# A change to a kernel

A Trainium2 kernel in Tile. Each change is traced through the code before it is run; then its result is given, and at the end why.

## The reference

~~~python
import jax, jax.numpy as jnp
from jax import lax
import numpy as np
D_MODEL = 1024
BATCH = 1
SEQ = 256
DEPTH = 2
D_MIX = D_MODEL
SB_WIDTH = D_MIX // 2
CONV_WIDTH = D_MIX - SB_WIDTH
SB_HEAD_DIM = 64
SB_HEADS = SB_WIDTH // SB_HEAD_DIM
CONV_K = 3
Q_BLOCK = 128
D_FF = 7 * D_MODEL // 2
N_EXPERTS = 8
TOP_K = 2
D_PLE = 256
N_DENSE = (DEPTH + 1) // 2
N_MOE = DEPTH // 2
D_IN_PROJ = 3 * SB_WIDTH + 3 * CONV_WIDTH
EPS = 1e-6
kernel_name = "hybrid_stickbreak_shortconv_moe_ple"
def rmsnorm(x, g):
    xf = x.astype(jnp.float32)
    y = xf * lax.rsqrt(jnp.mean(xf * xf, axis=-1, keepdims=True) + EPS)
    return (y * g.astype(jnp.float32)).astype(x.dtype)
def stick_breaking_attention(q, k, v):
    bsz, nh, s_len, dh = q.shape
    dtype = q.dtype
    qf = q.astype(jnp.float32)
    kf = k.astype(jnp.float32)
    vf = v.astype(jnp.float32)
    scale = 1.0 / np.sqrt(dh).astype(np.float32)
    n_blocks = s_len // Q_BLOCK
    q_blocks = qf.reshape(bsz, nh, n_blocks, Q_BLOCK, dh).transpose(2, 0, 1, 3, 4)
    key_pos = jnp.arange(s_len)
    def one_block(args):
        q_blk, blk_idx = args
        z = jnp.einsum('bhqd,bhkd->bhqk', q_blk, kf) * scale
        q_pos = blk_idx * Q_BLOCK + jnp.arange(Q_BLOCK)
        causal = key_pos[None, :] < q_pos[:, None]
        log_beta = jax.nn.log_sigmoid(z)
        log_one_minus = jnp.where(causal, jax.nn.log_sigmoid(-z), 0.0)
        later = lax.cumsum(log_one_minus, axis=3, reverse=True) - log_one_minus
        weights = jnp.where(causal, jnp.exp(log_beta + later), 0.0)
        return jnp.einsum('bhqk,bhkd->bhqd', weights, vf)
    out = lax.map(one_block, (q_blocks, jnp.arange(n_blocks)))
    out = out.transpose(1, 2, 0, 3, 4).reshape(bsz, nh, s_len, dh)
    return out.astype(dtype)
def causal_depthwise_conv(u, w, bias):
    ch = u.shape[-1]
    rhs = w.reshape(CONV_K, 1, ch).astype(u.dtype)
    out = lax.conv_general_dilated(
        u, rhs, window_strides=(1,), padding=[(CONV_K - 1, 0)],
        dimension_numbers=('NWC', 'WIO', 'NWC'), feature_group_count=ch)
    return out + bias.astype(u.dtype)
def swiglu(x, w1, w3, w2):
    return (jax.nn.silu(x @ w1) * (x @ w3)) @ w2
def moe_swiglu(x, router_w, w1, w3, w2):
    bsz, s_len, d = x.shape
    xt = x.reshape(bsz * s_len, d)
    logits = (xt @ router_w).astype(jnp.float32)
    top_vals, top_idx = lax.top_k(logits, TOP_K)
    gates = jax.nn.softmax(top_vals, axis=-1)
    combine = jnp.sum(jax.nn.one_hot(top_idx, N_EXPERTS, dtype=jnp.float32)
                      * gates[..., None], axis=1).astype(x.dtype)
    out = jnp.zeros_like(xt)
    for e in range(N_EXPERTS):
        out = out + combine[:, e:e + 1] * swiglu(xt, w1[e], w3[e], w2[e])
    return out.reshape(bsz, s_len, d)
def setup_inputs(seed: int = 0) -> dict:
    key = jax.random.key(seed)
    ks = jax.random.split(key, 24)
    def nrm(k, shape, scale):
        return jax.random.normal(k, shape, jnp.float32) * scale
    def gain(k, shape):
        return 1.0 + 0.02 * jax.random.normal(k, shape, jnp.float32)
    return {
        "x": nrm(ks[0], (BATCH, SEQ, D_MODEL), 1.0),
        "p": nrm(ks[1], (DEPTH, BATCH, SEQ, D_PLE), 1.0),
        "mix_norm_g": gain(ks[2], (DEPTH, D_MODEL)),
        "w_in": nrm(ks[3], (DEPTH, D_MODEL, D_IN_PROJ), D_MODEL ** -0.5),
        "q_norm_g": gain(ks[4], (DEPTH, SB_HEAD_DIM)),
        "k_norm_g": gain(ks[5], (DEPTH, SB_HEAD_DIM)),
        "conv_w": nrm(ks[6], (DEPTH, CONV_K, CONV_WIDTH), CONV_K ** -0.5),
        "conv_b": nrm(ks[7], (DEPTH, CONV_WIDTH), 0.02),
        "attn_out_g": gain(ks[8], (DEPTH, SB_WIDTH)),
        "conv_out_g": gain(ks[9], (DEPTH, CONV_WIDTH)),
        "w_o": nrm(ks[10], (DEPTH, D_MIX, D_MODEL), D_MIX ** -0.5),
        "ffn_norm_g": gain(ks[11], (DEPTH, D_MODEL)),
        "dense_w1": nrm(ks[12], (N_DENSE, D_MODEL, D_FF), D_MODEL ** -0.5),
        "dense_w3": nrm(ks[13], (N_DENSE, D_MODEL, D_FF), D_MODEL ** -0.5),
        "dense_w2": nrm(ks[14], (N_DENSE, D_FF, D_MODEL), D_FF ** -0.5),
        "router_w": nrm(ks[15], (N_MOE, D_MODEL, N_EXPERTS), D_MODEL ** -0.5),
        "moe_w1": nrm(ks[16], (N_MOE, N_EXPERTS, D_MODEL, D_FF), D_MODEL ** -0.5),
        "moe_w3": nrm(ks[17], (N_MOE, N_EXPERTS, D_MODEL, D_FF), D_MODEL ** -0.5),
        "moe_w2": nrm(ks[18], (N_MOE, N_EXPERTS, D_FF, D_MODEL), D_FF ** -0.5),
        "ple_norm_g": gain(ks[19], (DEPTH, D_MODEL)),
        "ple_gate_w": nrm(ks[20], (DEPTH, D_MODEL, D_MODEL), D_MODEL ** -0.5),
        "ple_proj_w": nrm(ks[21], (DEPTH, D_PLE, D_MODEL), D_PLE ** -0.5),
    }
def reference(x, p, mix_norm_g, w_in, q_norm_g, k_norm_g, conv_w, conv_b,
              attn_out_g, conv_out_g, w_o, ffn_norm_g, dense_w1, dense_w3, dense_w2,
              router_w, moe_w1, moe_w3, moe_w2, ple_norm_g, ple_gate_w, ple_proj_w):
    bsz, s_len, _ = x.shape
    h = x
    for i in range(DEPTH):
        a = rmsnorm(h, mix_norm_g[i])
        proj = a @ w_in[i]
        q, k, v = (proj[..., 0:SB_WIDTH],
                   proj[..., SB_WIDTH:2 * SB_WIDTH],
                   proj[..., 2 * SB_WIDTH:3 * SB_WIDTH])
        off = 3 * SB_WIDTH
        u, c_gate, b_gate = (proj[..., off:off + CONV_WIDTH],
                             proj[..., off + CONV_WIDTH:off + 2 * CONV_WIDTH],
                             proj[..., off + 2 * CONV_WIDTH:off + 3 * CONV_WIDTH])
        def heads(t):
            return t.reshape(bsz, s_len, SB_HEADS, SB_HEAD_DIM).transpose(0, 2, 1, 3)
        qh = rmsnorm(heads(q), q_norm_g[i])
        kh = rmsnorm(heads(k), k_norm_g[i])
        vh = heads(v)
        attn = stick_breaking_attention(qh, kh, vh)
        attn = attn.transpose(0, 2, 1, 3).reshape(bsz, s_len, SB_WIDTH)
        conv = b_gate * causal_depthwise_conv(c_gate * u, conv_w[i], conv_b[i])
        mixed = jnp.concatenate([rmsnorm(attn, attn_out_g[i]),
                                 rmsnorm(conv, conv_out_g[i])], axis=-1)
        h = h + mixed @ w_o[i]
        f = rmsnorm(h, ffn_norm_g[i])
        if i % 2 == 0:
            j = i // 2
            h = h + swiglu(f, dense_w1[j], dense_w3[j], dense_w2[j])
        else:
            j = i // 2
            h = h + moe_swiglu(f, router_w[j], moe_w1[j], moe_w3[j], moe_w2[j])
        gate = jax.nn.sigmoid(rmsnorm(h, ple_norm_g[i]) @ ple_gate_w[i])
        h = h + gate * (p[i] @ ple_proj_w[i])
    return h
_drawn_inputs = setup_inputs
def setup_inputs(seed=0):
    import zlib
    import numpy as np
    out = dict(_drawn_inputs(seed))
    spreads = {}
    factors = {'q_norm_g': 3.925,
     'k_norm_g': 7.594,
     'attn_out_g': 2.98,
     'conv_out_g': 2.71,
     'ple_norm_g': 29.512,
     'ffn_norm_g': 3.111}
    for name, (base, spread) in spreads.items():
        noise = np.random.default_rng([zlib.crc32(name.encode()), seed]).standard_normal(out[name].shape)
        drawn = base * np.exp(spread * noise) if base else spread * noise
        out[name] = __import__('jax').numpy.asarray(drawn.astype(out[name].dtype))
    for name, factor in factors.items():
        out[name] = (out[name] * factor).astype(out[name].dtype)
    return out
~~~

## The kernel

This version passes the check below. Parts that the changes do not touch are left out, as marked.

~~~python
from contextlib import ExitStack
import concourse.bass as bass
import concourse.tile as tile
from concourse import mybir
from concourse._compat import with_exitstack
F32 = mybir.dt.float32
BF16 = mybir.dt.bfloat16
F32R = mybir.dt.float32r
I32 = mybir.dt.int32
AF = mybir.ActivationFunctionType
ALU = mybir.AluOpType
AX = mybir.AxisListType
PSUM = bass.MemoryType.PSUM
P = 128
D = 1024
S = 256
NT = S // P
KD = D // P
NE = 8
NH = 8
DH = 64
NB = 7
AHEAD = 3
EPS = 1e-6
G_MIX, G_FFN, G_PLE = 0, 16, 32
G_ATT, G_CONV = 48, 56
C_W, C_B = 64, 88
G_Q, G_K = 96, 98
ROUTER = 100
NPAR = 164
C_ID, C_LT, C_GT, C_ONE, C_IOTA, C_E = 0, 128, 256, 384, 512, 640
NCONST = 704
@with_exitstack
def trunk(ctx: ExitStack, tc: tile.TileContext, a, out):
    nc = tc.nc
    pool = lambda name, bufs=1, **k: ctx.enter_context(tc.tile_pool(name=name, bufs=bufs, **k))
# ... lines 37 to 42 left out
    junkp = pool("junkp", 1)
    acc = pool("acc", 4, space=PSUM)
    mm = pool("mm", 2, space=PSUM)
    tp = pool("tp", 2, space=PSUM)
    par = const.tile([P, NPAR], F32, name="par")
    nc.sync.dma_start(par, a["par"])
    cst = const.tile([P, NCONST], F32, name="cst")
# ... lines 50 to 55 left out
    mhalf = const.tile([P, 8], F32, name="mhalf")
    nc.vector.memset(mhalf, -0.5)
    gqk = const.tile([P, 2], F32, name="gqk")
    nc.vector.scalar_tensor_tensor(gqk, par[:, G_Q:G_Q + 2], 0.125, par[:, G_K:G_K + 2],
                                   op0=ALU.mult, op1=ALU.mult)
    h = [state.tile([P, D], F32, name=f"h{t}") for t in range(NT)]
    def load(src, w=2048):
        raw = rawp.tile([P, w], F32, tag="raw", name="raw")
        nc.sync.dma_start(raw, src)
        return raw
    def split(raw, w=2048, pieces=1):
        wh = wp.tile([P, w], F32R, tag="wh", name="wh")
        wl = wp.tile([P, w], F32R, tag="wl", name="wl")
        n = w // pieces
        for i in range(pieces):
            cs = slice(i * n, (i + 1) * n)
            nc.scalar.copy(wh[:, cs], raw[:, cs])
            nc.vector.tensor_sub(wl[:, cs], raw[:, cs], wh[:, cs].bitcast(F32))
        return wh, wl
    plan = []
    for l in range(2):
        plan += [(a["w_in"][l, j, hf], 512 if j < 3 else S) for j in range(6) for hf in range(2)]
        plan += [(a["w_o"][l, n, i], 512) for i in range(2) for n in range(2)]
        emb = [(a["w_p"][l], D)]
        if l == 1:
            plan += emb
        for e in range(1 if l == 0 else NE):
            up = [a[n] if l == 0 else a[n][e] for n in (("d_w1", "d_w3") if l == 0 else ("m_w1", "m_w3"))]
            dn = a["d_w2"] if l == 0 else a["m_w2"][e]
            plan += [[(w[b, hf], 512) for w in up for hf in range(2)] + [(dn[b, hf], D) for hf in range(2)]
                     for b in range(NB)]
        if l == 0:
            plan += emb
        plan += [(a["w_g"][l, n, hf], 512) for n in range(2) for hf in range(2)]
    flat = []
    late = []
    for i, x in enumerate(plan):
        if isinstance(x, list):
            flat += x[:4] + late
            late = x[4:]
            if i + 1 == len(plan) or not isinstance(plan[i + 1], list):
                flat += late
                late = []
        else:
            flat.append(x)
    plan = flat
    ready = []
    used = [0]
    def prepare(upto):
        while len(ready) < min(upto, len(plan)):
            src, n = plan[len(ready)]
            w = src.shape[-1]
            ready.append([x.rearrange("p (k n) -> p k n", n=n) for x in split(load(src, w), w)])
    def weights(src=None, n=None):
        if src is not None:
            return [x.rearrange("p (k n) -> p k n", n=n) for x in split(load(src))]
        i = used[0]
        used[0] += 1
        prepare(i + AHEAD)
        w, ready[i] = ready[i], None
        return w
    def mm3(ps, lh, ll, rh, rl, start, stop):
        nc.tensor.matmul(ps, ll, rh, start=start, stop=False)
        nc.tensor.matmul(ps, lh, rl, start=False, stop=False)
        nc.tensor.matmul(ps, lh, rh, start=False, stop=stop)
    def rstd(dst, ss, n):
        ms = small.tile(list(ss.shape), F32, tag="ms", name="ms")
        nc.vector.tensor_scalar(ms, ss, 1.0 / n, EPS, op0=ALU.mult, op1=ALU.add)
        nc.gpsimd.tensor_tensor(dst, ms, mhalf[:, 0:ss.shape[-1]], op=ALU.pow)
    class TokenRstd:
        def __init__(self):
            self.ss = small.tile([P, 2, NT], F32, tag="ss", name="ss")
            self.r = None
        def part(self, n):
            for t in range(NT):
                junk = junkp.tile([P, 512], BF16, tag="junk", name="junk")
                nc.scalar.activation(junk, h[t][:, n * 512:(n + 1) * 512], AF.Square,
                                     accum_out=self.ss[:, n, t:t + 1])
        def done(self):
            nc.vector.tensor_add(self.ss[:, 0, :], self.ss[:, 0, :], self.ss[:, 1, :])
            self.r = small.tile([P, NT], F32, tag="r", name="r")
            rstd(self.r, self.ss[:, 0, :], D)
    def scaled_split(dh, dl, src, g):
        nc.scalar.activation(dh, src, AF.Identity, scale=g)
        nc.vector.scalar_tensor_tensor(dl, src, g, dh.bitcast(F32), op0=ALU.mult, op1=ALU.subtract)
    def x_tiles():
        return (xp.tile([P, KD, S], F32R, tag="xh", name="xh"),
                xp.tile([P, KD, S], F32R, tag="xl", name="xl"))
    class Transposed:
        def __init__(self, g0):
            self.g0 = g0
            self.h, self.l = x_tiles()
            self.rs = TokenRstd()
        def step(self, k, pl=tp, tag="t"):
            pt = pl.tile([P, 512], F32, tag=tag, name="pt")
            for t in range(NT):
                for kk in range(2):
                    nc.tensor.transpose(pt[:, kk * S + t * P:kk * S + (t + 1) * P],
                                        h[t][:, (k + kk) * P:(k + kk + 1) * P], ident)
            for kk in range(2):
                scaled_split(self.h[:, k + kk, :], self.l[:, k + kk, :], pt[:, kk * S:(kk + 1) * S],
                             par[:, self.g0 + k + kk:self.g0 + k + kk + 1])
        def rest(self):
            self.step(4)
            self.step(6)
            self.rs.part(0)
            self.rs.part(1)
            self.rs.done()
    def run(chunks, between=()):
        between = dict(between)
        for i, c in enumerate(chunks):
            c()
            for f in between.get(i, ()):
                f()
    def gemm_tokens(xh, xl, k0s, pss, done, srcs=None):
        chunks = []
        held = {}
        def chunk(i, t):
            if t == 0:
                held[i] = weights(*((srcs[i], 512) if srcs is not None else ()))
            if i == 0 and t == 0:
                held["ps"] = pss()
            wh, wl = held[i]
            ts = slice(t * P, (t + 1) * P)
            for k in range(4):
                kk = k0s[i] + k
                mm3(held["ps"][t], xh[:, kk, ts], xl[:, kk, ts], wh[:, k, :], wl[:, k, :],
                    start=(i == 0 and k == 0), stop=(i == len(k0s) - 1 and k == 3))
            if i == len(k0s) - 1:
                done(t, held["ps"][t])
        for i in range(len(k0s)):
            for t in range(NT):
                chunks.append(lambda i=i, t=t: chunk(i, t))
        return chunks
    def banks(name, pl=acc, tag="acc"):
        return lambda: [pl.tile([P, 512], F32, tag=tag, name=name) for _ in range(NT)]
    def mixer(l, xt, after):
        with tc.tile_pool(name="att", bufs=2) as ap, tc.tile_pool(name="att1", bufs=1) as a1:
            if l == 0:
                xh, xl = x_tiles()
                rs = TokenRstd()
                raw = rawp.tile([P, 4, 512], F32, tag="raw", name="raw")
                xr = rawp.tile([P, KD, S], F32, tag="raw", name="xr")
                wh = wp.tile([P, 4, 512], F32R, tag="wh", name="wh")
                wl = wp.tile([P, 4, 512], F32R, tag="wl", name="wl")
                ready.append((wh, wl))
                src = plan[0][0].rearrange("p (k n) -> p k n", n=512)
                for k in range(0, 4, 2):
                    nc.sync.dma_start(xr[:, k:k + 2, :], a["xT"][:, k:k + 2, :])
                    nc.sync.dma_start(raw[:, k:k + 2, :], src[:, k:k + 2, :])
                nc.sync.dma_start(xr[:, 4:8, :], a["xT"][:, 4:8, :])
                for k in range(KD):
                    scaled_split(xh[:, k, :], xl[:, k, :], xr[:, k, :], par[:, G_MIX + k:G_MIX + k + 1])
                    if k < 4:
                        nc.scalar.copy(wh[:, k, :], raw[:, k, :])
                        nc.vector.tensor_sub(wl[:, k, :], raw[:, k, :], wh[:, k, :].bitcast(F32))
            else:
                xh, xl, rs = xt.h, xt.l, xt.rs
            qk = rawp.tile([P, 2, 4, S], F32, tag="raw", name="qk")
            qT, kT = qk[:, 0], qk[:, 1]
            v = a1.tile([P, NT, 512], F32, tag="v", name="v")
            qn = {}
            def tokens_in():
                for t in range(NT):
                    nc.sync.dma_start(h[t], a["x"][t])
                rs.part(0)
                rs.part(1)
                rs.done()
                nc.sync.dma_start(cst, a["cst"])
            def qkv_done(j):
                def done(t, ps):
                    rt = rs.r[:, t:t + 1]
                    if j == 2:
                        nc.scalar.activation(v[:, t, :], ps, AF.Identity, scale=rt)
                        return
                    sq = a1.tile([P, 512], F32, tag="sq", name="sq")
                    nc.scalar.activation(sq, ps, AF.Square, scale=rt)
                    s8 = small.tile([P, NH], F32, tag="s8", name="s8")
                    nc.vector.reduce_sum(s8, sq.rearrange("p (a d) -> p a d", d=DH), axis=AX.X)
                    r8 = small.tile([P, NH], F32, tag="r8", name="r8")
                    rstd(r8, s8, DH)
                    nc.vector.tensor_scalar(r8, r8, rt, None, op0=ALU.mult)
                    n = ap.tile([P, 512], F32, tag="qn", name="qn")
                    nc.vector.tensor_mul(n.rearrange("p (a d) -> p a d", d=DH),
                                         ps.rearrange("p (a d) -> p a d", d=DH),
                                         r8.rearrange("p (a o) -> p a o", o=1).broadcast_to([P, NH, DH]))
                    qn[j, t] = n
                return done
            def head_T(j, t):
                def go():
                    pt = tp.tile([P, 512], F32, tag="t", name="pt")
                    n = qn.pop((j, t))
                    for c in range(4):
                        nc.tensor.transpose(pt[:, c * P:(c + 1) * P], n[:, c * P:(c + 1) * P], ident)
                    pv = pt.rearrange("p (c q) -> p c q", q=P)
                    if j == 0:
                        nc.vector.tensor_copy(qT[:, :, t * P:(t + 1) * P], pv)
                    else:
                        nc.scalar.activation(kT[:, :, t * P:(t + 1) * P], pv, AF.Identity, scale=gqk[:, l:l + 1])
                return go
            rbc = a1.tile([P, S], F32, tag="rbc", name="rbc")
            r2bc = a1.tile([P, S], F32, tag="r2bc", name="r2bc")
            def spread():
                rb = a1.tile([P, NT, P], F32, tag="rb", name="rb")
                prb = tp.tile([P, 512], F32, tag="t", name="prb")
                for t in range(NT):
                    nc.vector.tensor_scalar(rb[:, t, :], ones, rs.r[:, t:t + 1], None, op0=ALU.mult)
                    nc.tensor.matmul(prb[:, t * P:(t + 1) * P], rb[:, t, :], ident, start=True, stop=True)
                nc.scalar.copy(rbc, prb[:, 0:S])
                nc.scalar.activation(r2bc, prb[:, 0:S], AF.Square)
            mh, ml = x_tiles()
            sqs = [a1.tile([P, S], F32, tag=f"sqs{i}", name="sqs") for i in range(2)]
            def mixed(i, k, src):
                gcol = (G_ATT, G_CONV)[i] + l * 4 + k
                scaled_split(mh[:, i * 4 + k, :], ml[:, i * 4 + k, :], src, par[:, gcol:gcol + 1])
                if k == 0:
                    nc.scalar.activation(sqs[i], src, AF.Square)
                else:
                    sq = ap.tile([P, S], F32, tag="sqk", name="sqk")
                    nc.scalar.activation(sq, src, AF.Square)
                    nc.gpsimd.tensor_add(sqs[i], sqs[i], sq)
            mask = lt.rearrange("p (o q) -> p o q", o=1).broadcast_to([P, 2, P])
            hd = {}
            def scores(i):
                hp, hs = i // 2, slice(i % 2 * DH, (i % 2 + 1) * DH)
                z = acc.tile([P, 512], F32, tag="acc", name="z")
# ... lines 282 to 284 left out
                tt = ap.tile([P, 384], F32, tag="tt", name="tt", bufs=4)
# ... lines 286 to 288 left out
                sp = ap.tile([P, 3, P], F32, tag="sp", name="sp", bufs=3)
# ... lines 290 to 292 left out
                lb = ap.tile([P, 384], F32, tag="lb", name="lb", bufs=3)
                nc.vector.scalar_tensor_tensor(lb, zz, 0.0, tt, op0=ALU.min, op1=ALU.subtract)
                hd[i] = (sp, lb)
            def weigh(i):
                sp, lb = hd[i]
                later = acc.tile([P, 512], F32, tag="acc", name="later")
                nc.tensor.matmul(later[:, 0:384], gt, sp.rearrange("p c q -> p (c q)"), start=True, stop=False)
                nc.tensor.matmul(later[:, P:S], ones, sp[:, 2, :], start=False, stop=True)
                nc.vector.tensor_sub(lb, lb, later[:, 0:384])
                w = ap.tile([P, 3, P], F32, tag="tt", name="w", bufs=4)
                nc.scalar.activation(w.rearrange("p c q -> p (c q)"), lb, AF.Exp)
                nc.gpsimd.tensor_mul(w[:, 0:3:2, :], w[:, 0:3:2, :], mask)
                hd[i] = w
            def values(i):
                hp, hs = i // 2, slice(i % 2 * DH, (i % 2 + 1) * DH)
                w = hd.pop(i)
                if i % 2 == 0:
                    hd["po"] = tp.tile([P, 512], F32, tag="t", name="po")
                po = hd["po"]
                hc = slice(i * DH, (i + 1) * DH)
                nc.tensor.matmul(po[hs, 0:S], v[:, 0, hc], w.rearrange("p c q -> p (c q)")[:, 0:S],
                                 start=True, stop=False)
                nc.tensor.matmul(po[hs, P:S], v[:, 1, hc], w[:, 2, :], start=False, stop=True)
                if i % 2 == 1:
                    mixed(0, hp, po[:, 0:S])
            g = a1.tile([P, 4, S + 2], F32, tag="g", name="g")
            nc.vector.memset(g[:, :, 0:2], 0.0)
            held = {}
            def conv_chunk(j, c):
# ... lines 322 to 324 left out
                ps = mm.tile([P, 512], F32, tag="mm", name="pu")
# ... lines 326 to 333 left out
                else:
                    bs = a1.tile([P, S], F32, tag="bs", name="bs")
                    nc.vector.tensor_mul(bs, ps[:, 0:S], rbc)
                    cv = ap.tile([P, S], F32, tag="cv", name="cv")
# ... lines 338 to 371 left out
            def part_rstd(i):
                pss_ = tp.tile([P, 512], F32, tag="t", name="pss")
                for t in range(NT):
                    nc.tensor.matmul(pss_[:, t:t + 1], sqs[i][:, t * P:(t + 1) * P], ones[:, 0:1],
                                     start=True, stop=True)
                rm[i] = small.tile([P, NT], F32, tag=f"rm{i}", name="rm")
                rstd(rm[i], pss_[:, 0:NT], 512)
                while wait:
                    wait.pop(0)()
            def out_done(i, n):
                def done(t, ps):
                    def add():
                        hn = h[t][:, n * 512:(n + 1) * 512]
                        nc.vector.scalar_tensor_tensor(hn, ps, rm[i][:, t:t + 1], hn, op0=ALU.mult, op1=ALU.add)
                    if rm[i] is None:
                        wait.append(add)
                    else:
                        add()
                return done
            part = lambda i, n: gemm_tokens(mh, ml, (i * 4,), banks("po"), out_done(i, n))
            (c0, c1), (c2, c3), (c4, c5), (c6, c7) = part(0, 0), part(0, 1), part(1, 0), part(1, 1)
            c0(); c1()
# ... lines 394 to 398 left out
            c6()
            nxt.step(0)
            c7()
            nxt.step(2)
            return nxt
    def hidden_T(m, fp):
        pt = tp.tile([P, 512], F32, tag="t", name="pt")
        for c in range(4):
            nc.tensor.transpose(pt[:, c * P:(c + 1) * P], m[:, c * P:(c + 1) * P], ident)
        th = fp.tile([P, 4, P], F32R, tag="th", name="th")
        tl = fp.tile([P, 4, P], F32R, tag="tl", name="tl")
        pv = pt.rearrange("p (c q) -> p c q", q=P)
        nc.scalar.copy(th, pv)
        nc.vector.tensor_sub(tl, pv, th.bitcast(F32))
        return th, tl
    def dense(l, xt):
        with tc.tile_pool(name="ffn", bufs=4) as fp:
            xh, xl = xt.h, xt.l
            accs = [[None] * 2 for _ in range(NT)]
            def down(b, hf, hts):
                wh, wl = weights()
                for n in range(2):
                    ns = slice(n * 512, (n + 1) * 512)
                    for t in range(NT):
                        if accs[t][n] is None:
                            accs[t][n] = acc.tile([P, 512], F32, tag="acc", name="y")
                        th, tl = hts[t]
                        for c in range(2):
                            mm3(accs[t][n], th[:, hf * 2 + c, :], tl[:, hf * 2 + c, :],
                                wh[:, c, ns], wl[:, c, ns],
                                start=(b == 0 and hf == 0 and c == 0),
                                stop=(b == NB - 1 and hf == 1 and c == 1))
            prev = None
            for b in range(NB):
                ss = {}
                ms = {}
                def gate_done(t, ps):
                    ss[t] = fp.tile([P, 512], F32, tag="s", name="s")
                    nc.scalar.activation(ss[t], ps, AF.Silu, scale=xt.rs.r[:, t:t + 1])
                def up_done(t, ps):
                    ms[t] = fp.tile([P, 512], F32, tag="m", name="m")
                    nc.vector.scalar_tensor_tensor(ms[t], ps, xt.rs.r[:, t:t + 1], ss[t],
                                                   op0=ALU.mult, op1=ALU.mult)
                c1 = gemm_tokens(xh, xl, (0, 4), banks("p1", mm, "mm"), gate_done)
                c3 = gemm_tokens(xh, xl, (0, 4), banks("p3", mm, "mm"), up_done)
                run(c1 + c3, {0: [xt.rest]} if b == 0 else ())
                if prev is not None:
                    down(b - 1, 0, prev)
                    nxt = [hidden_T(ms[0], fp)]
                    down(b - 1, 1, prev)
                    nxt.append(hidden_T(ms[1], fp))
                    prev = nxt
                else:
                    prev = [hidden_T(ms[t], fp) for t in range(NT)]
            down(NB - 1, 0, prev)
            down(NB - 1, 1, prev)
            for n in range(2):
                for t in range(NT):
                    hn = h[t][:, n * 512:(n + 1) * 512]
                    nc.vector.tensor_add(hn, hn, accs[t][n])
    class Route:
        def __init__(self, l):
            self.l = l
            self.rs = TokenRstd()
            self.hh = rawp.tile([P, NT, D], F32R, tag="raw", name="hh")
            self.hl = rawp.tile([P, NT, D], F32R, tag="raw", name="hl")
            self.hT = xp.tile([P, KD, S], F32, tag="xh", name="hT")
            self.lg = [mm.tile([P, 512], F32, tag="mm", name="plg") for _ in range(NT)]
            self.rg = const.tile([P, KD, NE], F32, tag="rg", name="rg")
# ... lines 468 to 470 left out
            self.bits = const.tile([P, 2, P], BF16, tag="bits", name="bits")
            nc.vector.tensor_copy(self.bits[:, 0, :], lt)
            nc.vector.tensor_copy(self.bits[:, 1, :], ones)
        def half(self, n, t):
            pt = tp.tile([P, 4, P], F32, tag="t", name="pt")
            for k in range(4):
                nc.tensor.transpose(pt[:, k, :], h[t][:, (n * 4 + k) * P:(n * 4 + k + 1) * P], ident)
            ts = slice(t * P, (t + 1) * P)
            nc.scalar.copy(self.hT[:, n * 4:n * 4 + 2, ts], pt[:, 0:2, :])
            nc.vector.tensor_copy(self.hT[:, n * 4 + 2:n * 4 + 4, ts], pt[:, 2:4, :])
        def step(self, k):
            self.half(0, k // 2)
        def logits(self, n, t):
            for k in range(n * 4, n * 4 + 4):
                nc.tensor.matmul(self.lg[t][:, 0:NE], self.hT[:, k, t * P:(t + 1) * P], self.rg[:, k, :],
                                 start=(k == 0), stop=(k == KD - 1))
        def parts(self, n):
            cs = slice(n * 512, (n + 1) * 512)
            for t in range(NT):
                nc.scalar.copy(self.hh[:, t, cs], h[t][:, cs])
                nc.vector.tensor_sub(self.hl[:, t, cs], h[t][:, cs], self.hh[:, t, cs].bitcast(F32))
        def choose(self, fill, mp, rp):
            self.mp, self.rp = mp, rp
            sh4 = [P, NT, NE, NE]
            lg = rp.tile([P, NT, NE], F32, tag="lg", name="lg")
            for t in range(NT):
                nc.vector.tensor_copy(lg[:, t, :], self.lg[t][:, 0:NE])
            own = lg.rearrange("p t (e o) -> p t e o", o=1).broadcast_to(sh4)
            oth = lg.rearrange("p t (o f) -> p t o f", o=1).broadcast_to(sh4)
            big = rp.tile(sh4, F32, tag="big", name="big")
            eq = rp.tile(sh4, F32, tag="eq", name="eq")
            nc.vector.tensor_tensor(eq, oth, own, op=ALU.is_equal)
            nc.vector.tensor_tensor(big, oth, own, op=ALU.is_gt)
            eqf = eq.rearrange("p t e f -> p t (e f)")
            nc.vector.tensor_mul(eqf, eqf, cst[:, C_E:C_E + 64].rearrange("p (o x) -> p o x", o=1)
                                 .broadcast_to([P, NT, 64]))
            nc.vector.tensor_add(big, big, eq)
            rank = rp.tile([P, NT, NE], F32, tag="rank", name="rank")
            nc.vector.reduce_sum(rank, big, axis=AX.X)
            sel = mp.tile([P, NT, NE], F32, tag="sel", name="sel")
            selb = rp.tile([P, NT, NE], BF16, tag="selb", name="selb")
            nc.vector.tensor_single_scalar(selb, rank, 1.5, op=ALU.is_lt)
            nc.vector.tensor_single_scalar(sel, rank, 1.5, op=ALU.is_lt)
            pp = tp.tile([P, 512], F32, tag="t", name="ppos")
            ltb, oneb = self.bits[:, 0, :], self.bits[:, 1, :]
            fill[0]()
            nc.tensor.matmul(pp[:, 0:8], ltb, selb[:, 0, :], start=True, stop=True)
            nc.tensor.matmul(pp[:, 8:16], ltb, selb[:, 1, :], start=True, stop=False)
            nc.tensor.matmul(pp[:, 8:16], oneb, selb[:, 0, :], start=False, stop=True)
            nc.tensor.matmul(pp[:, 16:24], oneb, selb[:, 0, :], start=True, stop=False)
            nc.tensor.matmul(pp[:, 16:24], oneb, selb[:, 1, :], start=False, stop=True)
            pos = mp.tile([P, NT, NE], F32, tag="pos", name="pos")
            nc.vector.tensor_copy(pos.rearrange("p t e -> p (t e)"), pp[:, 0:16])
            self.sel, self.pos, self.lgs, self.cnts = sel, pos, lg, pp
            fill[1]()
        def gates(self):
            mp, rp, r, lg = self.mp, self.rp, self.rs.r, self.lgs
            bc = lambda c: c.rearrange("p (t o) -> p t o", o=1).broadcast_to([P, NT, NE])
            self.r = mp.tile([P, NT], F32, tag="rk", name="rk")
            nc.vector.tensor_copy(self.r, r)
            nc.vector.tensor_mul(lg, lg, bc(r))
            top = rp.tile([P, NT], F32, tag="top", name="top")
            nc.vector.reduce_max(top, lg, axis=AX.X)
            gate = mp.tile([P, NT, NE], F32, tag="gate", name="gate")
            nc.vector.tensor_sub(gate, lg, bc(top))
            nc.scalar.activation(gate, gate, AF.Exp)
            nc.vector.tensor_mul(gate, gate, self.sel)
            den = rp.tile([P, NT], F32, tag="den", name="den")
            nc.vector.reduce_sum(den, gate, axis=AX.X)
            nc.vector.reciprocal(den, den)
            nc.vector.tensor_mul(gate, gate, bc(den))
            cmax = rp.tile([P, 1], F32, tag="cmax", name="cmax")
            nc.vector.reduce_max(cmax, self.cnts[:, 16:24], axis=AX.X)
            self.cnt = mp.tile([P, 1], I32, tag="cnt", name="cnt")
            nc.vector.tensor_copy(self.cnt, cmax)
            self.gate = gate
    class Gather:
        def __init__(self, rt, pos, es, mp):
            self.rt, self.n, self.mp = rt, len(es), mp
            self.sl = mp.tile([P, NT, self.n, P], F32R, tag="sl", name="sl")
            for t in range(NT):
                for i, e in enumerate(es):
                    nc.vector.tensor_scalar(self.sl[:, t, i, :], iota, pos[:, t, e], rt.sel[:, t, e],
                                            op0=ALU.is_equal, op1=ALU.mult)
            self.h, self.l = x_tiles()
        def step(self, k):
            w = self.n * P
            pt = tp.tile([P, 512], F32, tag="t", name="pg")
            for kk in range(2):
                i = 0
                for t in range(NT):
                    for src in (self.rt.hl, self.rt.hh):
                        nc.tensor.matmul(pt[:, kk * S:kk * S + w], src[:, t, (k + kk) * P:(k + kk + 1) * P],
                                         self.sl[:, t, :, :].rearrange("p i s -> p (i s)"),
                                         start=(i == 0), stop=(i == 2 * NT - 1))
                        i += 1
            for kk in range(2):
                gc = G_FFN + self.rt.l * 8 + k + kk
                scaled_split(self.h[:, k + kk, 0:w], self.l[:, k + kk, 0:w], pt[:, kk * S:kk * S + w],
                             par[:, gc:gc + 1])
        def slots(self, i):
            pt = tp.tile([P, 512], F32, tag="t", name="psl")
            sl = [self.sl[:, t, i, :].bitcast(F32) for t in range(NT)]
            for t in range(NT):
                nc.tensor.transpose(pt[:, t * P:(t + 1) * P], sl[t], ident)
            for t in range(NT):
                nc.tensor.matmul(pt[:, S:S + 1], sl[t], self.rt.r[:, t:t + 1], start=(t == 0), stop=(t == NT - 1))
            slT = self.mp.tile([P, S], F32R, tag="slT", name="slT")
            rk = self.mp.tile([P, 1], F32, tag="rslot", name="rslot")
            nc.vector.tensor_copy(rk, pt[:, S:S + 1])
            nc.vector.tensor_copy(slT, pt[:, 0:S])
            return slT, rk
    def expert_up(ws, b, g, i, rk, fp):
        ts = slice(i * P, (i + 1) * P)
        st = {}
        def chunk(j, hf):
            if hf == 0:
                st[j] = mm.tile([P, 512], F32, tag="mm", name="pe")
            wh, wl = weights(*((ws[j](b, hf), 512) if ws else ()))
            for k in range(4):
                kk = hf * 4 + k
                mm3(st[j], g.h[:, kk, ts], g.l[:, kk, ts], wh[:, k, :], wl[:, k, :],
                    start=(kk == 0), stop=(kk == KD - 1))
            if hf == 1:
                if j == 0:
                    st["s"] = fp.tile([P, 512], F32, tag="s", name="s")
                    nc.scalar.activation(st["s"], st[0], AF.Silu, scale=rk())
                else:
                    st["m"] = fp.tile([P, 512], F32, tag="m", name="m")
                    nc.vector.scalar_tensor_tensor(st["m"], st[1], rk(), st["s"], op0=ALU.mult, op1=ALU.mult)
        return [lambda j=j, hf=hf: chunk(j, hf) for j in range(2) for hf in range(2)], st
    def expert_down(w2, b, ht, ys):
        def chunk(hf):
            if b == 0 and hf == 0:
                ys.extend(acc.tile([P, 512], F32, tag="acc", name="y") for _ in range(2))
            th, tl = ht
            wh, wl = weights(*((w2(b, hf), D) if w2 else ()))
            for n in range(2):
                ns = slice(n * 512, (n + 1) * 512)
                for c in range(2):
                    mm3(ys[n], th[:, hf * 2 + c, :], tl[:, hf * 2 + c, :], wh[:, c, ns], wl[:, c, ns],
                        start=(b == 0 and hf == 0 and c == 0), stop=(b == NB - 1 and hf == 1 and c == 1))
        return [lambda: chunk(0), lambda: chunk(1)]
    def y_split(ys, y, n):
        if not y:
            t = rawp.tile([P, 2, D], F32R, tag="raw", name="y")
            y.extend((t[:, 0], t[:, 1]))
        ns = slice(n * 512, (n + 1) * 512)
        nc.scalar.copy(y[0][:, ns], ys[n])
        nc.vector.tensor_sub(y[1][:, ns], ys[n], y[0][:, ns].bitcast(F32))
    def combine(y, slT, gcol, n):
        ns = slice(n * 512, (n + 1) * 512)
        for t in range(NT):
            pc = tp.tile([P, 512], F32, tag="t", name="pc")
            nc.tensor.matmul(pc, slT[:, t * P:(t + 1) * P], y[1][:, ns], start=True, stop=False)
            nc.tensor.matmul(pc, slT[:, t * P:(t + 1) * P], y[0][:, ns], start=False, stop=True)
            nc.vector.scalar_tensor_tensor(h[t][:, ns], pc, gcol(t), h[t][:, ns], op0=ALU.mult, op1=ALU.add)
    class Moe:
        def __init__(self, rt, m1, mp):
            self.rt, self.m1, self.mp = rt, m1, mp
        def pair(self, p):
            return Gather(self.rt, self.rt.pos, [slice(e, e + 1) for e in (2 * p, 2 * p + 1)], self.mp)
        def route(self, fill):
            mp, rt = self.mp, self.rt
            rt.logits(0, 0)
            rt.logits(0, 1)
            rt.half(1, 0)
            rt.half(1, 1)
            rt.logits(1, 0)
            rt.logits(1, 1)
            rt.parts(1)
            rt.choose(fill[0:2], self.m1, self.m1)
            g = self.pair(0)
            fill[2]()
            g.step(0)
            g.step(2)
            fill[3]()
            g.step(4)
            g.step(6)
            rt.rs.part(0)
            rt.rs.part(1)
            rt.rs.done()
            rt.gates()
            return g
        def main(self, first):
            mp, rt = self.mp, self.rt
            col = lambda e: slice(e, e + 1)
            g = {0: first}
            ys = {e: [] for e in range(NE)}
            yp = {e: [] for e in range(NE)}
            ht = None
            sT = {}
            for e in range(NE):
                gcol = lambda t, e=e - 1: rt.gate[:, t, col(e)]
                for b in range(NB):
                    up, st = expert_up(None, b, g[e // 2], e % 2, lambda: sT[e][1], mp)
                    pe_, pb = (e, b - 1) if b else (e - 1, NB - 1)
                    dn = expert_down(None, pb, ht, ys[pe_]) if pe_ >= 0 else ()
                    up[0]()
                    if b == 0:
                        sT[e] = g[e // 2].slots(e % 2)
                    up[1]()
                    if b == 1 and e:
                        combine(yp[e - 1], sT[e - 1][0], gcol, 0)
                    up[2]()
                    if b == 1 and e:
                        combine(yp[e - 1], sT[e - 1][0], gcol, 1)
                    up[3]()
                    if e % 2 == 1 and e < NE - 1:
                        if b == 2:
                            g[e // 2 + 1] = self.pair(e // 2 + 1)
                        if 3 <= b < 7:
                            g[e // 2 + 1].step((b - 3) * 2)
                    if dn:
                        dn[0]()
                    ht = hidden_T(st["m"], mp)
                    if dn:
                        dn[1]()
                        if pb == NB - 1:
                            y_split(ys[pe_], yp[pe_], 0)
                            y_split(ys[pe_], yp[pe_], 1)
            e = NE - 1
            dn = expert_down(None, NB - 1, ht, ys[e])
            run(dn)
            for n in range(2):
                y_split(ys[e], yp[e], n)
                combine(yp[e], sT[e][0], lambda t: rt.gate[:, t, col(e)], n)
        def over(self):
            rt, mp = self.rt, self.mp
            pos2 = self.m1.tile([P, NT, NE], F32, tag="pos2", name="pos2")
            nc.vector.tensor_single_scalar(pos2, rt.pos, float(-P), op=ALU.add)
            with tc.For_i(0, NE, 1) as e:
                ce = bass.ds(e, 1)
                g = Gather(rt, pos2, [ce], mp)
                for k in range(0, KD, 2):
                    g.step(k)
                slT, rk = g.slots(0)
                ys, y = [], []
                w = lambda name: (lambda b, hf: a[name][ce, b, hf].rearrange("o p n -> (o p) n"))
                for b in range(NB):
                    up, st = expert_up([w("m_w1"), w("m_w3")], b, g, 0, lambda: rk, mp)
                    run(up)
                    run(expert_down(w("m_w2"), b, hidden_T(st["m"], mp), ys))
                for n in range(2):
                    y_split(ys, y, n)
                    combine(y, slT, lambda t: rt.gate[:, t, ce], n)
    def embedding(l, pp_):
        pp = pp_.tile([P, NT, D], F32, tag="pp", name="pp")
        st = {}
        def go(t, n):
            if not st:
                raw = load(a["pT"][l].rearrange("p k s -> p (k s)"), 2 * S)
                st["p"] = [pp_.tile([P, 2, S], F32R, tag=n, name=n) for n in ("ph", "pl")]
                ph, pl = [x.rearrange("p k s -> p (k s)") for x in st["p"]]
                nc.scalar.copy(ph, raw)
                nc.vector.tensor_sub(pl, raw, ph.bitcast(F32))
                st["w"] = weights()
            ph, pl = st["p"]
            wh, wl = st["w"]
            ts = slice(t * P, (t + 1) * P)
            ns = slice(n * 512, (n + 1) * 512)
            ps = acc.tile([P, 512], F32, tag="acc", name="ppp")
            for k in range(2):
                mm3(ps, ph[:, k, ts], pl[:, k, ts], wh[:, k, ns], wl[:, k, ns], start=(k == 0), stop=(k == 1))
            nc.scalar.copy(pp[:, t, ns], ps)
        return [lambda t=t, n=n: go(t, n) for t in range(NT) for n in range(2)], pp
    def gated_embedding(l, pp, xt, p2, nxt=None, src=None):
        def done(n):
            def f(t, ps):
                for c in range(2):
                    cs = slice(n * 512 + c * S, n * 512 + (c + 1) * S)
                    sg = p2.tile([P, S], F32, tag="sg", name="sg")
                    nc.scalar.activation(sg, ps[:, c * S:(c + 1) * S], AF.Sigmoid, scale=xt.rs.r[:, t:t + 1])
                    nc.vector.tensor_mul(sg, sg, pp[:, t, cs])
                    if l == 0:
                        nc.vector.tensor_add(h[t][:, cs], h[t][:, cs], sg)
                    else:
                        nc.vector.tensor_add(sg, sg, h[t][:, cs])
                        nc.sync.dma_start(out[t][:, cs], sg)
            return f
        c = []
        for n in range(2):
            c += gemm_tokens(xt.h, xt.l, (0, 4), banks("pgate"), done(n), None if src is None else [src[n, 0], src[n, 1]])
        between = {0: [xt.rest]}
        res = {}
        if nxt is not None:
            def make():
                res["x"] = nxt()
                res["x"].step(0)
            between[6] = [make]
            between[7] = [lambda: res["x"].step(2)]
        run(c, between)
        return res.get("x")
    with tc.manual_schedule(engines={mybir.EngineType.PE}):
        ffn = mixer(0, None, lambda: Transposed(G_FFN))
        dense(0, ffn)
        with tc.tile_pool(name="ple", bufs=1) as pp_, tc.tile_pool(name="ple2", bufs=4) as p2:
# ... lines 768 to 770 left out
            xt = Transposed(G_PLE)
            xt.step(0)
            prep[2]()
            xt.step(2)
            prep[3]()
            mix = gated_embedding(0, pp, xt, p2, lambda: Transposed(G_MIX + 8))
        rt = mixer(1, mix, lambda: Route(1))
        rt.parts(0)
        with tc.tile_pool(name="moe1", bufs=1) as m1, tc.tile_pool(name="moe2", bufs=2) as mp, \
                tc.tile_pool(name="ple2", bufs=4) as p2:
            prep, pp = embedding(1, m1)
            moe = Moe(rt, m1, mp)
            first = moe.route(prep)
            with tc.manual_schedule(engines={mybir.EngineType.Activation, mybir.EngineType.DVE}):
                moe.main(first)
            def last(src=None):
                xt = Transposed(G_PLE + 8)
                xt.step(0)
                xt.step(2)
                gated_embedding(1, pp, xt, p2, None, src)
            n = nc.values_load(rt.cnt[0:1, 0:1], min_val=0, max_val=S)
            last()
# ... lines 793 to 795 left out
def _layout(inp):
# ... lines 797 to 799 left out
    def rows(w, kb, nb):
        lead = w.shape[:-2]
        k, n = w.shape[-2:]
        w = w.reshape(*lead, k // (kb * P), kb, P, n // nb, nb)
        i = len(lead)
        w = w.transpose(*range(i), i + 3, i, i + 2, i + 1, i + 4)
        return c(w.reshape(*lead, n // nb, k // (kb * P), P, kb * nb))
    def down(w):
        lead = w.shape[:-2]
        w = w.reshape(*lead, NB, 2, 2, P, D)
        i = len(lead)
        return c(w.transpose(*range(i), i, i + 1, i + 3, i + 2, i + 4).reshape(*lead, NB, 2, P, 2 * D))
    w_in = np.empty((2, 6, 2, P, 2048), np.float32)
    w_in[:, 0:3] = rows(f["w_in"][:, :, 0:1536], 4, 512)
    w_in[:, 3:6] = rows(f["w_in"][:, :, 1536:], 8, 256).reshape(2, 3, 2, P, 2048)
    par = np.empty((P, NPAR), np.float32)
    col = lambda g, n: g.reshape(2, n, P).transpose(2, 0, 1).reshape(P, 2 * n)
    par[:, G_MIX:G_MIX + 16] = col(f["mix_norm_g"], 8)
    par[:, G_FFN:G_FFN + 16] = col(f["ffn_norm_g"], 8)
# ... lines 819 to 827 left out
    cst = np.zeros((P, NCONST), np.float32)
    cst[:, C_ID:C_ID + P] = i[:, None] == i[None]
    cst[:, C_LT:C_LT + P] = i[:, None] < i[None]
    cst[:, C_GT:C_GT + P] = i[:, None] > i[None]
    cst[:, C_ONE:C_ONE + P] = 1.0
    cst[:, C_IOTA:C_IOTA + P] = i[None]
    e = np.arange(NE)
    cst[:, C_E:C_E + 64] = (e[None, :] < e[:, None]).reshape(1, 64)
    return {
        "x": c(f["x"].reshape(NT, P, D)),
# ... lines 838 to 849 left out
        "m_w3": rows(f["moe_w3"][0], 4, 512),
        "m_w2": down(f["moe_w2"][0]),
    }
def kernel(**inputs):
# ... lines 854 to 858 left out
    aps = {n: nc.dram_tensor(n, v.shape, mybir.dt.from_np(v.dtype), kind="ExternalInput").ap()
           for n, v in arrays.items()}
    out = nc.dram_tensor("out", (NT, P, D), F32, kind="ExternalOutput").ap()
# ... lines 862 to 866 left out
~~~

## The check

Each version is built for the chip and then run in the instruction-level simulator with its race detector on. The run must end, and the outputs must be finite and agree with the reference within bounds. A version can fail by a data race, a semaphore race, a deadlock, NaN or inf, wrong values, a read of memory that it has not written, or a refusal by the build. The simulator fills memory that was never written with NaN and refuses most reads of bytes that still belong to an earlier tile. Tile gives a tile its slot at its first write; tiles of one tag take their slots in the order in which the code first writes them, while other ready work may be reordered; a deadlock over slots is found when the kernel is built.

## Change 1, to the kernel above

~~~diff
--- before.py
+++ after.py
@@ -101,11 +101,12 @@
     plan = flat
     ready = []
     used = [0]
+    pieces = [4]
     def prepare(upto):
         while len(ready) < min(upto, len(plan)):
             src, n = plan[len(ready)]
             w = src.shape[-1]
-            ready.append([x.rearrange("p (k n) -> p k n", n=n) for x in split(load(src, w), w)])
+            ready.append([x.rearrange("p (k n) -> p k n", n=n) for x in split(load(src, w), w, pieces[0])])
     def weights(src=None, n=None):
         if src is not None:
             return [x.rearrange("p (k n) -> p k n", n=n) for x in split(load(src))]
@@ -514,6 +515,7 @@
             pp = tp.tile([P, 512], F32, tag="t", name="ppos")
             ltb, oneb = self.bits[:, 0, :], self.bits[:, 1, :]
             fill[0]()
+            fill[1]()
             nc.tensor.matmul(pp[:, 0:8], ltb, selb[:, 0, :], start=True, stop=True)
             nc.tensor.matmul(pp[:, 8:16], ltb, selb[:, 1, :], start=True, stop=False)
             nc.tensor.matmul(pp[:, 8:16], oneb, selb[:, 0, :], start=False, stop=True)
@@ -522,7 +524,7 @@
             pos = mp.tile([P, NT, NE], F32, tag="pos", name="pos")
             nc.vector.tensor_copy(pos.rearrange("p t e -> p (t e)"), pp[:, 0:16])
             self.sel, self.pos, self.lgs, self.cnts = sel, pos, lg, pp
-            fill[1]()
+            fill[2]()
         def gates(self):
             mp, rp, r, lg = self.mp, self.rp, self.rs.r, self.lgs
             bc = lambda c: c.rearrange("p (t o) -> p t o", o=1).broadcast_to([P, NT, NE])
@@ -553,9 +555,9 @@
                     nc.vector.tensor_scalar(self.sl[:, t, i, :], iota, pos[:, t, e], rt.sel[:, t, e],
                                             op0=ALU.is_equal, op1=ALU.mult)
             self.h, self.l = x_tiles()
-        def step(self, k):
+        def step(self, k, pl=tp, tag="t"):
             w = self.n * P
-            pt = tp.tile([P, 512], F32, tag="t", name="pg")
+            pt = pl.tile([P, 512], F32, tag=tag, name="pg")
             for kk in range(2):
                 i = 0
                 for t in range(NT):
@@ -600,10 +602,13 @@
                     nc.vector.scalar_tensor_tensor(st["m"], st[1], rk(), st["s"], op0=ALU.mult, op1=ALU.mult)
         return [lambda j=j, hf=hf: chunk(j, hf) for j in range(2) for hf in range(2)], st
     def expert_down(w2, b, ht, ys):
+        st = []
         def chunk(hf):
+            if hf == 0:
+                st.extend(ht())
             if b == 0 and hf == 0:
                 ys.extend(acc.tile([P, 512], F32, tag="acc", name="y") for _ in range(2))
-            th, tl = ht
+            th, tl = st
             wh, wl = weights(*((w2(b, hf), D) if w2 else ()))
             for n in range(2):
                 ns = slice(n * 512, (n + 1) * 512)
@@ -639,14 +644,13 @@
             rt.logits(1, 0)
             rt.logits(1, 1)
             rt.parts(1)
-            rt.choose(fill[0:2], self.m1, self.m1)
+            rt.choose(fill, self.m1, self.m1)
             g = self.pair(0)
-            fill[2]()
             g.step(0)
             g.step(2)
+            g.step(4, acc, "acc")
+            g.step(6, acc, "acc")
             fill[3]()
-            g.step(4)
-            g.step(6)
             rt.rs.part(0)
             rt.rs.part(1)
             rt.rs.done()
@@ -656,18 +660,20 @@
             mp, rt = self.mp, self.rt
             col = lambda e: slice(e, e + 1)
             g = {0: first}
+            sT = {0: first.slots(0)}
             ys = {e: [] for e in range(NE)}
             yp = {e: [] for e in range(NE)}
             ht = None
-            sT = {}
             for e in range(NE):
                 gcol = lambda t, e=e - 1: rt.gate[:, t, col(e)]
                 for b in range(NB):
                     up, st = expert_up(None, b, g[e // 2], e % 2, lambda: sT[e][1], mp)
                     pe_, pb = (e, b - 1) if b else (e - 1, NB - 1)
-                    dn = expert_down(None, pb, ht, ys[pe_]) if pe_ >= 0 else ()
+                    dn = expert_down(None, pb, lambda: ht, ys[pe_]) if pe_ >= 0 else ()
                     up[0]()
-                    if b == 0:
+                    if (e, b) == (0, 1):
+                        ht = hidden_T(ht, mp)
+                    if b == 0 and e:
                         sT[e] = g[e // 2].slots(e % 2)
                     up[1]()
                     if b == 1 and e:
@@ -683,14 +689,14 @@
                             g[e // 2 + 1].step((b - 3) * 2)
                     if dn:
                         dn[0]()
-                    ht = hidden_T(st["m"], mp)
+                    ht = hidden_T(st["m"], mp) if dn else st["m"]
                     if dn:
                         dn[1]()
                         if pb == NB - 1:
                             y_split(ys[pe_], yp[pe_], 0)
                             y_split(ys[pe_], yp[pe_], 1)
             e = NE - 1
-            dn = expert_down(None, NB - 1, ht, ys[e])
+            dn = expert_down(None, NB - 1, lambda: ht, ys[e])
             run(dn)
             for n in range(2):
                 y_split(ys[e], yp[e], n)
@@ -710,7 +716,8 @@
                 for b in range(NB):
                     up, st = expert_up([w("m_w1"), w("m_w3")], b, g, 0, lambda: rk, mp)
                     run(up)
-                    run(expert_down(w("m_w2"), b, hidden_T(st["m"], mp), ys))
+                    ht = hidden_T(st["m"], mp)
+                    run(expert_down(w("m_w2"), b, lambda: ht, ys))
                 for n in range(2):
                     y_split(ys, y, n)
                     combine(y, slT, lambda t: rt.gate[:, t, ce], n)
@@ -781,6 +788,7 @@
             prep, pp = embedding(1, m1)
             moe = Moe(rt, m1, mp)
             first = moe.route(prep)
+            pieces[0] = 2
             with tc.manual_schedule(engines={mybir.EngineType.Activation, mybir.EngineType.DVE}):
                 moe.main(first)
             def last(src=None):
~~~

### Trace

1. The hunks in order.
- `pieces = [4]`: `prepare` splits each weight tile in 4 column pieces, later 2; tags "raw", "wh", "wl".
- `choose`: `fill[1]()` moves before the `pp` matmuls and `fill[2]()` takes the end; pool `acc` (4 slots), `tp` tag "t" (2 slots).
- `Gather.step` gains `pl`, `tag`.
- `expert_down`: `ht` becomes a callable, read once at `hf == 0` into `st`.
- `route`: steps 4 and 6 write "acc" banks; `fill[3]()` follows them.
- `main`: `first.slots(0)` moves before the loop; `hidden_T` of (e,b)=(0,0) is deferred to (0,1); tags "m", "th", "tl", "slT", "rslot" in `mp` (2 slots).
- `over`: `ht` is wrapped in a lambda.
- `pieces[0] = 2` before `moe.main`.

2. Pieces. `n = w // pieces`: with the width 2048 of `w_in` and of `down` (`2 * D`), n = 512 or 1024. The slices `i * n:(i + 1) * n` cover all columns once, so `wh` and `wl` are fully written, each `wl[:, cs]` after its own `wh[:, cs]`. ScalarE copies and VectorE subtracts on SBUF operands that start at partition 0 and at multiples of 2048 bytes, which is legal. The shape of `w_p` is built in lines left out of `_layout`; its use `wh[:, k, ns]` with k<2 and n=D needs 2048 columns. The bytes allocated are unchanged.

3. The count of "t" tiles in `route`. `self.cnts = pp` keeps `pp` alive until `gates` runs `nc.vector.reduce_max(cmax, self.cnts[:, 16:24], axis=AX.X)`. So in trace order `pp` holds one of the two "t" slots through the whole gather.
- Before: in that order steps 0, 2, 4 and 6 all went through the one other slot.
- Now, in that order: step 0 takes that slot, step 2 takes it after the `scaled_split` reads of step 0, and steps 4 and 6 use "acc".
- Those reads need only `par` and the tiles `g.h`, `g.l`; none needs `gates`.
The chain of "t" releases has no cycle here.

4. The "acc" slots in `route`. The first writes come in the order `ppp`(fill 0), `ppp`(1), `ppp`(2), `pg`(4), `pg`(6), `ppp`(3). Each `ppp` is freed by `nc.scalar.copy(pp[:, t, ns], ps)`, each `pg` by `scaled_split`. The fifth and sixth tiles reuse the slots of fill 0 and fill 1, whose copies depend only on earlier matmuls. The `pg` shape [128, 512] F32 equals the tag's size, one bank.

Are two groups in one bank safe? kk=0 writes columns 0:256 in four matmuls and ends before kk=1 starts at 256:512. The Trainium skill, "PSUM — Partial Sum Buffer", states that a first matmul clears bits over the bank and leaves the data. Group 0 is complete by then and is only read afterwards, so its sums stand.

5. The moved fills. `fill[0]` loads `pT` and calls `weights()` once, guarded by `if not st`; later fills reuse `st["w"]`. `fill[1]` now sits on TensorE between `fill[0]` and the `pp` matmuls; `pp` gets its slot at its first matmul, after both.

`fill[3]` now reads `st["w"]` after all gather steps. Does a "wh" slot wait on it in a cycle? No `weights()` call lies between `fill[0]` and `main`, so the number of live "wh" tiles is the same as before. The splits prepared ahead were issued inside `fill[0]`. All four fills still run once: (t,n) = (0,0), (0,1), (1,0), (1,1), which covers `pp`. `fill[3]` needs only an "acc" slot, freed as in step 4.

6. `first.slots(0)` before the loop. It reads `self.rt.r`, written in `gates` by `nc.vector.tensor_copy(self.r, r)`, which `route` traces earlier. Its `psl` can take the slot that step 2 left, so it need not wait for `pp`. It writes columns 0:256 by transposes and column 256 by two matmuls, and reads only those. `sT[0][1]` is first read in `up[1]` of (0,0), after the write. For e≥1 the call stays at b=0. "slT" has 2 slots: `sT[2]` is written at (2,0), and `sT[0]` was last read by `combine` at (1,1).

7. The trips of `main`.
- (0,0): `pe_ = -1`, `dn = ()`, so `ht = st["m"]`, the m tile of block 0, written in `up[3]`.
- (0,1): `dn` is built with `lambda: ht`. After `up[0]`, `ht = hidden_T(ht, mp)` gives th0, tl0. `up[3]` writes m1 into the second "m" slot. `dn[0]` runs `st.extend(ht())` and captures th0, tl0 with `pb = 0`, allocating `ys[0]`. Then `ht` becomes th1, tl1 in the second slots.
- Does `dn[1]` see the new `ht`? It runs with hf=1, skips the call, and takes `th, tl = st`, the local list of `expert_down`, still th0, tl0.
- (0,2): `dn[0]` captures th1. `hidden_T` then writes th2, which needs the slot of th0, last read by `dn[1]` of (0,1), earlier on TensorE.
- (1,0): `pe_, pb = 0, 6`, and `ht` is th6 of expert 0, as wanted; `y_split` follows.
- Last: after (7,6), `ht` is block 6 of expert 7 and `run(dn)` captures it at chunk 0.
Every down product pairs block b with its own hidden tile.

8. The queue neighbours at (0,1). ScalarE and VectorE run under a manual schedule, and the Trainium skill, "TensorE: Matmul & The Clock Gate", gives their queues as strict FIFO. The deferred `nc.scalar.copy(th, pv)` stands after the split issued by `up[0]`'s `weights()` and before those of `up[1]`. That earlier split needs a "wh" slot freed by matmuls traced before it, at the same prefetch distance as every other trip. The transposes need m0, written on VectorE in (0,0), and a "t" slot; `pp` was released in `gates` and `psl` by its two copies. Every wait points backward in trace order.

9. The weight order. The `weights()` calls still come as up 0 to 3, then down 0 and 1 of the previous block, matching `x[:4] + late`. No call was added, removed or swapped.

10. `over`. `ht` is assigned and `run` calls both chunks within the same trip, so the lambda reads the current block. Its call site is in lines left out. No explicit waits are removed anywhere in the diff; Tile derives them from the accesses.

11. The forecast. No fault was found: indices, slot chains and first writes all close. The riskiest new access is the late read of `ht` through the lambda while `ht` is reassigned between `dn[0]` and `dn[1]`; `st.extend(ht())` at `hf == 0` with `th, tl = st` closes it. The remaining risk is a slot cycle over "acc" or "wh", whose pool sizes are partly in lines left out. The version should pass.

Verdict before the run: it passes the check (chance of passing: 88 in 100).

### Result

The version passed the check.

## Why change 1 passed

A near version gave wrong values:

~~~text
output 0 (1, 256, 1024): relative error 5.722e-01 (under 2e-2 is asked for); farthest at (0, 111, 578): 15.518625259399414 for -14.815119743347168
~~~

From that version to this one:

~~~diff
--- before.py
+++ after.py
@@ -603,8 +603,11 @@
         return [lambda j=j, hf=hf: chunk(j, hf) for j in range(2) for hf in range(2)], st
     def expert_down(w2, b, ht, ys):
+        st = []
         def chunk(hf):
+            if hf == 0:
+                st.extend(ht())
             if b == 0 and hf == 0:
                 ys.extend(acc.tile([P, 512], F32, tag="acc", name="y") for _ in range(2))
-            th, tl = ht()
+            th, tl = st
             wh, wl = weights(*((w2(b, hf), D) if w2 else ()))
             for n in range(2):
~~~

The weak point is the name `ht` in `Moe.main`. `dn` is built with `lambda: ht` before `up[0]()`, because at (e,b)=(0,1) `ht` still names the m tile until `ht = hidden_T(ht, mp)` runs. The lambda reads late, and `ht = hidden_T(st["m"], mp) if dn else st["m"]` rebinds the name between `dn[0]()` and `dn[1]()`. `st.extend(ht())` at `hf == 0`, with `th, tl = st`, reads it once, so both halves of down block `pb` use that block's hidden tile. In the kernel before the change, `ht` was passed by value when `dn` was built. The rule comes from the code: a Python lambda looks the name up at the call.

The near version has `th, tl = ht()` in both chunks. Its `dn[1]` multiplies `th[:, 2:4, :]` of the block just computed by the `hf=1` weights of the previous block; at `pb == NB - 1` that tile belongs to the next expert and its token slots. Of the 56 down blocks in `main`, 55 are mispaired in half their contraction; the one after the loop has no rebinding between its chunks. The tiles read are written and ordered by Tile, so the values stay finite, which fits the message: relative error 5.722e-01, 15.518625259399414 for -14.815119743347168.

On a chip. No chip run of this version is shown, and a pass in the simulator leaves that open.

The trace in hindsight. Step 7 decided it: it asked whether `dn[1]` sees the new `ht` and closed on `th, tl = st`; the near run confirms that line as the guard. One sentence of step 5 is false, with no effect on the verdict: it says the splits prepared ahead were issued inside `fill[0]`, but `prepare(i + AHEAD)` adds only one tile per call there, so `fill[0]` issues one of the two and the last `weights()` call of `mixer` issued the other. Step 2 inferred the width of `w_p` from its use, since its layout is left out. Steps 3, 5 and 8 argued the slot chains without the pool sizes for "xh", "wh" and "raw", also left out, and step 4 assumed which "acc" slots the fifth and sixth tiles take. The build finished, which settles the slot-cycle doubt of step 11. Step 10 rested on a left-out call site; whether `over` executed in the check is not shown.

To carry over. When a change replaces a tile argument with `lambda: name` for chunks that are called at different points, list each call of the lambda and check whether the name is rebound between them. Where the name is rebound between them, chunks that must share one tile need it captured before that rebinding, as here once, at the first chunk.
